# A change to a kernel

A Trainium2 kernel in raw Bass. Each change is traced through the code before it is run; then its result is given, and at the end why.

## The inputs

From the reference program:

~~~python
D_MODEL = 1024
BATCH = 1
SEQ = 256
DEPTH = 1
D_MIX = D_MODEL
D_CONV = D_MIX // 2
D_RET = D_MIX - D_CONV
N_RET_HEADS = 4
RET_HEAD_DIM = D_RET // N_RET_HEADS
CONV_WIDTH = 31
CHUNK = 128
D_FF = ((8 * D_MODEL // 3 + 255) // 256) * 256
D_PLE = 256
ROPE_BASE = 10000.0
EPS = 1e-6
D_IN = 2 * D_CONV + 4 * D_RET
GRID_W = 64
MEM_LEN = 256
HG_HEADS = 8
HG_DIM = 128
HG_WIDTH = HG_HEADS * HG_DIM
HG_CHUNK = 64
NA_HEADS = 8
NA_DIM = 64
NA_WIDTH = NA_HEADS * NA_DIM
NA_KH = 8
NA_KW = 16
CA_HEADS = 4
CA_DIM = 128
CA_WIDTH = CA_HEADS * CA_DIM
N_BRANCH = 3
D_FF_2 = 2816
CONV_W = 3
F_FLOOR = 1e-12
MASK_NEG = -1e30
IN_SIZES = (HG_WIDTH,) * 5 + (NA_WIDTH,) * 3 + (CA_WIDTH,) + (D_MODEL,) * N_BRANCH
IN_COLS = sum(IN_SIZES)
_drawn_inputs = setup_inputs
def setup_inputs(seed=0):
    out = dict(first_inputs(seed))
    for name, value in second_inputs(seed + 1).items():
        if name != "x":
            out[name + "_2"] = value
    return out
def setup_inputs(seed=0):
    import zlib
    import numpy as np
    out = dict(_drawn_inputs(seed))
    spreads = {}
    factors = {'mix_pre_norm': 4.206,
     'conv_dw_b': 4.367,
     'conv_ln_w': 7.924,
     'conv_ln_b': 8.0,
     'mix_post_norm': 7.139,
     'ffn_pre_norm': 7.204,
     'ffn_post_norm': 8.0,
     'ple_post_norm': 27.666,
     'norm_mix_2': 8.0,
     'hg_gnorm_2': 8.0,
     'na_rpb_2': 33.574,
     'mem_norm_2': 21.428,
     'norm_ffn_2': 19.438,
     'conv_b_2': 39.753,
     'norm_final_2': 21.562}
    for name, (base, spread) in spreads.items():
        noise = np.random.default_rng([zlib.crc32(name.encode()), seed]).standard_normal(out[name].shape)
        drawn = base * np.exp(spread * noise) if base else spread * noise
        out[name] = __import__('jax').numpy.asarray(drawn.astype(out[name].dtype))
    for name, factor in factors.items():
        out[name] = (out[name] * factor).astype(out[name].dtype)
    return out
~~~

## The kernel

This version passes the check below. Parts that the changes do not touch are left out, as marked.

~~~python
from contextlib import ExitStack
import numpy as np
import concourse.bass as bass
from concourse import mybir
P = 128
D = 1024
S = 256
KT = D // P
DC = 512
DFF = 2816
FT = DFF // P
CW = 31
# ... lines 13 to 17 left out
HG = 8
NA = 8
CA = 4
RET = 4
# ... lines 22 to 26 left out
PJ = 3
# ... lines 28 to 65 left out
        before = [m for m in RING if m < n and b in filled_banks(m) + read_banks(m)]
# ... lines 67 to 123 left out
def split_target(n):
    return min(NUNITS, (FIRST_BLOCK[n + 1] - 1) // UB + UNITS)
# ... lines 126 to 129 left out
def program(nc, x_tok, mem_tok, pt, wstream, wproj, vecs, gains, consts, rope_tab, decay_tab, rpb, out, toep, uconv):
    ctx = ExitStack()
    with ctx:
        def sb(name, shape):
            return ctx.enter_context(nc.sbuf_tensor(name, [P] + shape, F32))
        def sem(name):
            return ctx.enter_context(nc.semaphore(name))
# ... lines 137 to 158 left out
        rstd = place("rstd", [2 * S])
        std = place("std", [S])
        sums = place("sums", [3, len(TOKEN_NORMS)])
        eps = place("eps", [1])
# ... lines 163 to 202 left out
        v_hg = at(48, "v_hg", 2, D)
        st_hg = at(56, "st_hg", HG, 4 * P)
# ... lines 205 to 210 left out
        o_hg = at(16, "o_hg", HG, S)
        hg_sq = at(24, "hg_sq", HG, S)
        merged = at(24, "merged", KT, S)
        o_hg_s = at(32, "o_hg_s", 2, HG, S, dt=R32)
# ... lines 215 to 220 left out
        gate_hg = sq
# ... lines 222 to 226 left out
        ring = ctx.enter_context(nc.psum_tensor("ring", [P, PJ + 1, 2, S], F32))
        pj = [ring[:, i] for i in range(PJ)]
        st = ring[:, PJ].rearrange("p a s -> p (a s)")
        acc = ctx.enter_context(nc.psum_tensor("acc", [P, 2, D], F32))
        acc4 = acc[:].rearrange("p t (b a s) -> p (t b) a s", b=2, a=2)
        sc = [acc[:, i // 2, 512 * (i % 2):512 * (i % 2) + 512] for i in range(4)]
# ... lines 233 to 262 left out
        hg_hi = sem("hg_hi")
        hg_split = sem("hg_split")
# ... lines 265 to 283 left out
        sc_done = sem("sc_done")
        s_ready = sem("s_ready")
        o_copied = sem("o_copied")
# ... lines 287 to 292 left out
        st_mask = sem("st_mask")
        st_far = sem("st_far")
        st_cross = sem("st_cross")
        hg_squares = sem("hg_squares")
# ... lines 297 to 302 stand in the diff
        toep_load = sem("toep_load")
        toep_sel = sem("toep_sel")
        zero_ready = sem("zero_ready")
        logits_ready = sem("logits_ready")
# ... lines 307 to 317 left out
        dve_chain = sem("dve_chain")
# ... lines 319 to 322 left out
        def col(name, i=0):
            c = VEC[name] + i
            return vec[:, c:c + 1]
        def mat(name, i=0):
            c = CONST[name] + i * P
            return con[:, c:c + P]
# ... lines 329 to 363 left out
        SC_RET, SC_RO = 0, RET
        SC_LEVEL = 2 * RET
        SC_CROSS = SC_LEVEL + 1 + len(LEVELS)
        SC_HGO = SC_CROSS + 4
        def near(lo, n, shift=0):
            v = st_hg[lo:lo + n].rearrange("p a (b c) -> p a b c", c=P)
            return v[:, :, 0:4:3, lo % P + shift:lo % P + shift + n]
        def level_bank(i):
            return sc[(i + 1) % 4]
        SIDE_FILLS = [(name, j) for name, j, _, _ in FILLS if name in ("hi", "hg", "nq", "nk", "nv", "cq")]
        LEVEL_AFTER = {1: 0, 3: 1, 5: 2, 7: 3, 9: 4, 11: 5, 12: 6}
        DIAGONAL_AFTER, CROSS_AFTER = 1, 13
# ... lines 376 to 381 stand in the diff
            return v.bitcast(F32)
        def partners(first, b):
            n = first.shape[-1] * (first.shape[1] if len(first.shape) == 3 else 1)
            return bass.AP(tensor=first.tensor, offset=first.offset,
# ... lines 386 to 388 left out
        def _(sp):
# ... lines 390 to 396 left out
            for n in range(NSLOTS):
# ... lines 398 to 402 left out
                if n == FIRST_BLOCK[fi("mhg", 1)] // 16:
                    sp.wait_ge(toep_row, 16)
                    sp.wait_ge(level_ready, 1 + len(LEVELS))
                    for half in range(2):
                        for hd in range(NA):
                            off = (hd * 15 + 5 - half) * P
                            src = bass.AP(tensor=toep.tensor, offset=toep.offset + off, ap=[[1, 64], [P, 6], [1, 64]])
                            sp.dma_start(toep_t[64 * half:64 * half + 64, hd].rearrange("p (d c) -> p d c", c=64),
# ... lines 411 to 422 left out
                if n == 8:
                    sp.wait_ge(pad_ready, 2)
                    sp.wait_ge(freed["dve"], freed_count(fi("conv", 3), "dve"))
                    rows = bass.AP(tensor=uconv.tensor, offset=uconv.offset,
                                   ap=[[CW + 1 + S, P], [P * (CW + 1 + S), len(PACKED)], [1, CW + 1 + S]])
                    sp.dma_start(rows, conv_in[:, PACKED[0]:PACKED[0] + len(PACKED)]).then_inc(conv_stored, 16)
                if n == 9:
                    sp.wait_ge(conv_stored, 16)
                    for a in range(TAPS):
                        rows = bass.AP(tensor=uconv.tensor, offset=uconv.offset + a,
                                       ap=[[CW + 1 + S, 32], [32 * (CW + 1 + S), len(PACKED) * 4], [1, UW]])
                        sp.dma_start(u4[32 * a:32 * a + 32], rows).then_inc(conv_loaded, 16)
                if n == FIRST_BLOCK[fi("wout")] // 16 + 2:
                    sp.wait_ge(sc_done, SC_RO + RET)
# ... lines 437 to 453 left out
            for p in range(4):
                tt, half = divmod(p, 2)
                sp.wait_ge(out_ready, p + 1)
                sp.dma_start(out[:, tt, 512 * half:512 * half + 512], y_tok[:, tt, 512 * half:512 * half + 512]
# ... lines 458 to 460 left out
        def _(pool):
            chain = [0]
            def link(ins):
                chain[0] += 1
                ins.then_inc(pool_chain, 1)
                return chain[0]
# ... lines 467 to 476 left out
            for i in range(len(PACKED)):
# ... lines 478 to 480 left out
                nc.gpsimd.tensor_tensor(w_conv[:, i], eye, taps, ALU.mult).then_inc(w_conv_ready, 1)
            fed = [0]
            def feed(target):
                for u in range(fed[0], target):
                    if LO_ENGINE[u] == "pool":
                        pool.wait_ge(hi_ready, u + 1)
                        nc.gpsimd.tensor_tensor(w_lo[:, u % UNITS], unit_of_raw(u), as_f32(w_hi[:, u % UNITS]),
                                                ALU.subtract).then_inc(lo_ready["pool"], 1)
                fed[0] = max(fed[0], target)
            feed(ahead_target(fi("mhg", 1)))
            pool.wait_ge(toep_load, 16 * 2 * NA)
            for half in range(2):
                feed(ahead_target(fi("mhg", 1 + 2 * half)))
                pool.wait_ge(lo_ready["pool"], lo_count(fed[0] - 1, "pool"))
                v = toep_t[64 * half:64 * half + 64].rearrange("p a (d c) -> p (a d) c", c=64)
                lo, hi = v[:, :, 16:64], v[:, :, 0:48]
                a = link(nc.gpsimd.affine_select(out=lo, in_=lo, compare_op=ALU.is_ge, fill=-1e30, base=55,
# ... lines 498 to 502 left out
                pool.wait_ge(toep_sel, half + 1)
            feed(NUNITS)
        @block.scalar
        def _(act):
            A = nc.scalar.activation
            chain = [0]
            fed = [0]
            def feed(target):
                for u in range(fed[0], target):
                    if u % 2 == 0:
                        act.wait_ge(slot_ready[(u // 2) % RAW], 16 * (u // 2 // RAW + 1))
                    if u >= UNITS:
                        act.wait_ge(pe_step, unit_step(u - UNITS))
                    nc.scalar.copy(w_hi[:, u % UNITS], unit_of_raw(u)).then_inc(hi_ready, 1)
                fed[0] = max(fed[0], target)
            def mean_square(name, tt, src, spare_out):
                n = NORM[name, tt]
                A(spare_out, src, ACT.Square, scale=1.0 / 32.0, accum_out=sums[:, 0, n:n + 1]).then_inc(mean_ready, 1)
            def deviation(name, tt):
                n = NORM[name, tt]
                act.wait_ge(mean_ready, n + 1)
                A(sums[:, 1, n:n + 1], sums[:, 0, n:n + 1], ACT.Sqrt, bias=eps[:, 0:1]).then_inc(dev_ready, 1)
            def sum_squares(stage, name, tt):
                wait_sum(act, stage, tt)
                mean_square(name, tt, acc[:, tt], q_tok[:, tt])
# ... lines 528 to 532 left out
            def turned_hi(stage, k):
                act.wait_ge(t_turned, 4 * TURNS.index(stage) + k + 1)
                nc.scalar.copy(turned_h(stage, k, 0), turned_bank(stage, k)).then_inc(t_hi, 1)
            def feed_next(stage, count):
                feed(end_unit(stage) + count)
            def root(name, n=S):
# ... lines 539 to 541 left out
                A(std[:, 0:n], st[:, 0:n], ACT.Sqrt, bias=eps[:, 0:1]).then_inc(root_done, 1)
            def prime(func):
                prime.count += 1
                A(spare[:, prime.count:prime.count + 1], spare[:, 0:1], func)
            prime.count = 0
            def level_keys(i):
                b = LEVELS[i]
                act.wait_ge(level_ready, i + 1)
                for half in range(2):
                    dst = k_mix[half].rearrange("p a s -> p (a s)").rearrange("p (n two b) -> p n two b", two=2, b=b)
# ... lines 552 to 561 stand in the diff
            def copy_fill(name, j, dst, func=None, view=None):
                wait_fill(name, j)
                src = bank(name, j)[:]
                if func is None:
                    nc.scalar.copy(dst, src).then_inc(freed["act"], 1)
                else:
                    A(dst, src, func).then_inc(freed["act"], 1)
            act.wait_ge(eps_ready, 2)
            prime(ACT.Sqrt)
# ... lines 571 to 576 left out
            feed(1)
            turned_hi("first", 2)
            turned_hi("first", 3)
            feed(ahead_target(0))
# ... lines 581 to 585 left out
            for j in range(4):
                wait_fill("conv", j)
                wait_gate_slot(act, "conv", j)
                A(gate_tmp[:, gate_slot("conv", j), 0], bank("conv", j)[:, 1], ACT.Sigmoid).then_inc(gate_done, 1)
            act.wait_ge(lb_exp, 1)
            A(lb[:, 1], lb[:, 0], ACT.Exp).then_inc(lb_exp, 1)
# ... lines 592 to 595 left out
            for i, t in enumerate(PACKED):
                act.wait_ge(packed_conv, i + 1)
                A(conv_y[:, t], sc[t][:, 0:S], ACT.Identity, bias=col("dw_b", t)).then_inc(packed_out, 1)
            prime(ACT.Sqrt)
# ... lines 600 to 604 left out
            A(sq[:, 0:4], conv_y[:], ACT.Square).then_inc(sq_ready, 1)
# ... lines 606 to 608 left out
            for j in range(4):
                A(conv_y[:, j], conv_y[:, j], ACT.Silu, bias=col("ln_b", j), scale=col("ln_w", j)).then_inc(mix_full, 1)
            act.wait_ge(s_ready, RET)
            for g in range(2):
                act.wait_ge(mix_full, 2 * g + 2)
                nc.scalar.copy(mix[:, 0, 2 * g:2 * g + 2], conv_y[:, 2 * g:2 * g + 2]).then_inc(mix_hi, 1)
            copy_fill("g", 1, g_ret[:, 2:4], ACT.Silu)
            prime(ACT.Sqrt)
            for hd in range(RET):
                act.wait_ge(sc_done, SC_RO + hd + 1)
                A(sq[:, 4 + hd], sc[hd][:, 0:S], ACT.Square).then_inc(ret_squares, 1)
                nc.scalar.copy(o_ret[:, hd], sc[hd][:, 0:S]).then_inc(o_copied, 1)
            for hd in range(RET):
                act.wait_ge(ret_stat, hd + 1)
                A(ret_inv[:, hd], sc[hd][:, 0:S], ACT.Sqrt, bias=eps[:, 0:1]).then_inc(ret_root, 1)
            copy_fill("memk", 0, mem_k[:, 0:2])
            for g in range(2):
                act.wait_ge(ret_full, g + 1)
                nc.scalar.copy(mix[:, 0, 4 + 2 * g:6 + 2 * g], o_ret[:, 2 * g:2 * g + 2]).then_inc(mix_hi, 1)
            copy_fill("memk", 1, mem_k[:, 2:4])
            prime(ACT.Sqrt)
            def proj_out(k):
                act.wait_ge(proj_done, k + 1)
                nc.scalar.copy(ple_p[:, k // 2, 512 * (k % 2):512 * (k % 2) + 512], flat(bank("proj", k))
                               ).then_inc(freed["act"], 1)
            feed(end_unit("wout"))
# ... lines 635 to 650 left out
            for j in range(23):
                if j < 22:
# ... lines 653 to 655 left out
                    A(gate_tmp[:, gate_slot("ff", j), 0], bank("ff", j)[:, 0], ACT.Silu).then_inc(gate_done, 1)
                if j:
                    wait_read(act, "ff", j - 1)
                    nc.scalar.copy(ff[:, 0, j - 1], prod_tmp[:, (j - 1) % 2]).then_inc(f_hi, 1)
            prime(ACT.Sqrt)
            feed(end_unit("down"))
# ... lines 662 to 671 left out
            feed(end_unit("ple") + 2)
            def ple_gate(tt):
                wait_sum(act, "ple", tt)
                A(y_tok[:, tt], acc[:, tt], ACT.Sigmoid).then_inc(gate_done, 1)
# ... lines 676 to 678 left out
            def memv_out(j):
                act.wait_ge(pe_step, fill_step(fi("memv", j)))
                nc.scalar.copy(mem_v[:, :, 256 * j:256 * j + 256], bank("memv", j)[:]).then_inc(freed["act"], 1)
# ... lines 682 to 686 left out
            prime(ACT.Sqrt)
# ... lines 688 to 702 left out
            for stage, f, k in (("hff", f_f, k_f), ("hfb", f_b, k_b)):
                for j in range(4):
                    wait_fill(stage, j)
                    A(f[:, 2 * j:2 * j + 2], bank(stage, j)[:], ACT.Sigmoid)
                    A(k[:, 2 * j:2 * j + 2], bank(stage, j)[:], ACT.Sigmoid, scale=-1.0).then_inc(freed["act"], 1)
            def diagonal():
                act.wait_ge(sc_done, SC_LEVEL + 1)
                nc.scalar.copy(st_near.rearrange("p a c -> p (a c)"), sc[0][:]).then_inc(st_diag, 1)
            def spread_near():
                act.wait_ge(st_mask, MASKED)
                for lo in range(0, P, 32):
                    nc.scalar.copy(near(lo, 32), st_near[lo:lo + 32].rearrange("p (a b) c -> p a b c", b=2))
            def spread_far(i):
                b = LEVELS[i]
                act.wait_ge(sc_done, SC_LEVEL + 1 + i + 1)
                banks = [sc[2]] if b == 32 else [sc[3], sc[0]]
                heads = HG // len(banks)
                for n, bank_ in enumerate(banks):
                    for lo in range(0, P, b):
                        shift = b if lo % (2 * b) == 0 else -b
                        ins = nc.scalar.copy(near(lo, b, shift)[:, heads * n:heads * n + heads],
                                             bank_[lo:lo + b].rearrange("p (a b c) -> p a b c", b=2, c=b))
                    ins.then_inc(st_far, 1)
            def cross():
                prime(ACT.Sqrt)
                for g in range(4):
                    act.wait_ge(sc_done, SC_CROSS + g + 1)
# ... lines 730 to 745 stand in the diff
            for e, (name, j) in enumerate(SIDE_FILLS):
                if name in ("hi", "nv"):
                    dst = (v_hg if name == "hi" else v_na)[:, :, 256 * j:256 * j + 256]
                    copy_fill(name, j, dst)
                elif name == "hg":
                    copy_fill(name, j, gate_hg[:, 2 * j:2 * j + 2], ACT.Silu)
# ... lines 752 to 755 left out
                if LEVEL_AFTER.get(e) == MASKED:
                    spread_near()
                if LEVEL_AFTER.get(e, 0) >= MASKED:
                    spread_far(LEVEL_AFTER[e])
# ... lines 760 to 768 stand in the diff
                    if HEADS[a][0] == "na":
                        src, scale = probs[:, a % 2, t * S:t * S + S], 1.0
                    else:
                        src, scale = sc[a % 2][:, t * S:t * S + S], float(P) ** -0.5
                    ins = A(probs[:, a % 2, t * S:t * S + S], src, ACT.Exp, bias=soft[:, a % 2, 0, t:t + 1],
                            scale=scale, accum_out=soft[:, a % 2, 1, t:t + 1])
                ins.then_inc(exp_ready, 1)
            def att_turn(a):
# ... lines 777 to 779 left out
                nc.scalar.copy(probs_t[:, a % 2], sc[2][:]).then_inc(pt_ready, 1)
            def att_out(a):
# ... lines 782 to 785 left out
                if kind == "ca":
                    nc.scalar.copy(o_ca[:, 0, i], sc[3][:, 0:S]).then_inc(o_att, 1)
                else:
                    nc.scalar.copy(o_na[:, 0, i // 2], sc[3][:, 0:S]).then_inc(o_att, 1)
            def att_slot(i):
                if i < NHEADS:
                    att_exp(i)
                if 1 <= i <= NHEADS:
                    att_turn(i - 1)
                if 2 <= i < NHEADS + 2:
                    att_out(i - 2)
# ... lines 797 to 810 stand in the diff
            x_squares("wout2", "ffn2", 0)
            feed_next("wout2", 2)
            turned_hi("wout2", 0)
            x_squares("wout2", "ffn2", 1)
# ... lines 815 to 818 left out
            for j in range(24):
                if j < 22:
# ... lines 821 to 824 left out
                    for i in range(2):
                        ins = A(gate_tmp[:, j % 2, i], bank("up", j)[:, i], ACT.Identity,
                                bias=col("conv_b", 22 * i + j), scale=col("conv_w", 44 + 22 * i + j))
                    ins.then_inc(up_lin, 1)
                if 1 <= j <= 22:
                    i = j - 1
                    wait_read(act, "up", i)
                    A(gate_tmp[:, i % 2, 0], gate_tmp[:, i % 2, 0], ACT.Gelu_apprx_tanh).then_inc(gelu_done, 1)
                if j >= 2:
                    act.wait_ge(up_full, j - 1)
                    nc.scalar.copy(ff[:, 0, j - 2], prod_tmp[:, j % 2]).then_inc(f_hi, 1)
            prime(ACT.Sqrt)
            feed(end_unit("down2"))
# ... lines 838 to 840 left out
        def _(dve):
            V = nc.vector
            chain = [0]
            def link(ins):
                chain[0] += 1
                ins.then_inc(dve_chain, 1)
                return chain[0]
            def after(n):
                dve.wait_ge(dve_chain, n)
            def over(v, n):
                return v.unsqueeze(1).to_broadcast([P, n, S])
            def root(name, dst, n=S):
                dve.wait_ge(root_done, ROOTS.index(name) + 1)
                V.reciprocal(dst, std[:, 0:n]).then_inc(stat_read, 1)
                dve.wait_ge(stat_read, STAT[name] + 1)
            fed = [0]
            def feed(target):
                for u in range(fed[0], target):
                    if LO_ENGINE[u] == "dve":
                        dve.wait_ge(hi_ready, u + 1)
                        V.tensor_tensor(w_lo[:, u % UNITS], unit_of_raw(u), as_f32(w_hi[:, u % UNITS]),
                                        ALU.subtract).then_inc(lo_ready["dve"], 1)
                fed[0] = max(fed[0], target)
            def feed_fill(name, j):
                feed(split_target(fi(name, j)))
            def feed_behind(name, j):
                feed(behind_target(fi(name, j)))
            def lo_part(split, full, a, b):
                return V.tensor_tensor(split[:, 1, a:b], full, as_f32(split[:, 0, a:b]), ALU.subtract)
            def feed_next(stage, count):
                feed(end_unit(stage) + count)
            def wait_gain(name):
                dve.wait_ge(load_gain[name], 16)
            def inverse(name, tt):
                n = NORM[name, tt]
                dve.wait_ge(dev_ready, n + 1)
                after(link(V.reciprocal(sums[:, 2, n:n + 1], sums[:, 1, n:n + 1])))
                return sums[:, 2, n:n + 1]
            def sum_scaled(name, tt):
                dve.wait_ge(mean_ready, NORM[name, tt] + 1)
                return link(V.tensor_tensor(y_tok[:, tt], acc[:, tt], gain[name][:], ALU.mult))
            def post_add(name, tt, scaled):
                r = inverse(name, tt)
                after(scaled)
                V.scalar_tensor_tensor(out=x[:, tt], in0=y_tok[:, tt], scalar=r, in1=x[:, tt], op0=ALU.mult,
# ... lines 886 to 889 left out
            def normed(src, name, tt, signal):
                r = inverse(name, tt)
                for half in range(2):
                    c = slice(512 * half, 512 * half + 512)
                    V.scalar_tensor_tensor(out=y_tok[:, tt, c], in0=src[:, tt, c], scalar=r, in1=gain[name][:, c],
                                           op0=ALU.mult, op1=ALU.mult).then_inc(signal, 1)
# ... lines 896 to 903 left out
            V.memset(eps[:], EPS).then_inc(eps_ready, 1)
# ... lines 905 to 915 left out
            def tap(j):
# ... lines 917 to 924 left out
                ins = V.scalar_tensor_tensor(out=conv_y[:, j], in0=src, scalar=weight, in1=conv_y[:, j],
# ... lines 926 to 937 left out
            for j in range(4):
# ... lines 939 to 941 left out
                V.tensor_tensor(conv_in[:, j, CW - 1:CW - 1 + S], bank("conv", j)[:, 0], gate_tmp[:, gate_slot("conv", j), 0],
                                ALU.mult).then_inc(freed["dve"], 1)
# ... lines 944 to 972 left out
            V.tensor_scalar(lb[:, 5], lb[:, 4], -1.0, 1.0, ALU.mult, ALU.add).then_inc(lb_ready, 1)
# ... lines 974 to 979 left out
            V.tensor_copy(rstd[:, S:2 * S], st[:, 0:S]).then_inc(stat_read, 1)
            dve.wait_ge(stat_read, STAT["ln_mean"] + 1)
            V.tensor_tensor(conv_y[:], conv_y[:], over(rstd[:, S:2 * S], 4), ALU.subtract).then_inc(conv_ready, 1)
            root("ln_var", rstd[:, 0:S])
            V.tensor_tensor(conv_y[:], conv_y[:], over(rstd[:, 0:S], 4), ALU.mult).then_inc(conv_ready, 1)
            feed_behind("g", 0)
            for hd in range(RET):
                dve.wait_ge(sc_done, SC_RET + hd + 1)
                V.tensor_tensor(s_ret[:, hd], sc[hd][:, 0:384], decay[:, hd], ALU.mult).then_inc(s_ready, 1)
# ... lines 989 to 992 left out
            def ret_gate(g):
                after(ret_norm.done)
                o = o_ret[:, 2 * g:2 * g + 2]
                V.tensor_tensor(o, o, g_ret[:, 2 * g:2 * g + 2], ALU.mult).then_inc(ret_full, 1)
            def mix_lo(p):
                dve.wait_ge(mix_hi, p + 1)
                full = conv_y[:, 2 * p:2 * p + 2] if p < 2 else o_ret[:, 2 * p - 4:2 * p - 2]
                lo_part(mix, full, 2 * p, 2 * p + 2).then_inc(mix_ready, 1)
# ... lines 1001 to 1040 left out
            for j in range(23):
                if j < 22:
# ... lines 1043 to 1048 left out
                    V.tensor_tensor(prod_tmp[:, j % 2], bank("ff", j)[:, 1], gate_tmp[:, gate_slot("ff", j), 0],
                                    ALU.mult).then_inc(freed["dve"], 1)
# ... lines 1051 to 1068 left out
            def ple_product(tt):
# ... lines 1070 to 1072 left out
                V.tensor_tensor(q_tok[:, tt], y_tok[:, tt], ple_p[:, tt], ALU.mult).then_inc(e_ready, 1)
                dve.wait_ge(e_ready, tt + 1)
                return link(V.tensor_tensor(y_tok[:, tt], q_tok[:, tt], gain["ple_post"][:], ALU.mult))
            scaled = [ple_product(0)]
            feed_next("ple", 3)
            scaled.append(ple_product(1))
# ... lines 1079 to 1090 left out
            for j in range(4):
# ... lines 1092 to 1094 left out
                q_scaled.append(link(V.tensor_scalar(q_s[:, 2 * j:2 * j + 2], q_s[:, 2 * j:2 * j + 2],
                                                     float(P) ** -0.5, None, ALU.mult)))
            k_scaled = []
            for d, (stage, f, k, q) in enumerate((("hff", f_f, k_f, q_f), ("hfb", f_b, k_b, q_b))):
                for j in range(4):
                    feed_fill(stage, j)
                    wait_read(dve, stage, j)
                    two = slice(2 * j, 2 * j + 2)
                    for t in (2 * j, 2 * j + 1):
                        c = d * 8 + t
                        last = link(V.tensor_scalar(f[:, t], f[:, t], lb[:, 5, c:c + 1],
                                                    lb[:, 4, c:c + 1], ALU.mult, ALU.add))
                    for t in (2 * j, 2 * j + 1):
                        c = d * 8 + t
                        scaled = link(V.tensor_scalar(k[:, t], k[:, t], lb[:, 5, c:c + 1], None, ALU.mult))
                    k_scaled.append(scaled)
                    after(last)
                    last = link(V.tensor_scalar(f[:, two], f[:, two], 1e-12, None, ALU.max))
                    if d:
                        after(k_scaled[4 + j])
                        V.tensor_tensor(ksum[:, two], k_f[:, two], k_b[:, two], ALU.add)
                    feed_behind(stage, j)
                    after(max(last, q_scaled[j]))
                    ins = V.tensor_tensor(q[:, two], q_s[:, two], f[:, two], ALU.mult)
            ins.then_inc(level_ready, 1)
            dve.wait_ge(level_ready, 1)
            def masks(i):
                dve.wait_ge(sc_done, SC_LEVEL + 1 + i + 1)
# ... lines 1123 to 1130 left out
            def grow(i):
# ... lines 1132 to 1140 left out
                V.tensor_tensor(qf, qf, bc(fa), ALU.mult)
                V.tensor_tensor(kf, kf, bc(fb_), ALU.mult)
                V.tensor_tensor(qb, qb, bc(bb_), ALU.mult)
                after(link(V.tensor_tensor(kb, kb, bc(ba), ALU.mult)))
                ga, gb = halves(f_fb[:])
                V.tensor_tensor(ga[:, :, 0:1], ga[:, :, 0:1], gb[:, :, 0:1], ALU.mult).then_inc(level_ready, 1)
                dve.wait_ge(level_ready, i + 2)
            for e, (name, j) in enumerate(SIDE_FILLS):
                feed_behind(name, j)
                if e in LEVEL_AFTER:
                    masks(LEVEL_AFTER[e])
# ... lines 1152 to 1175 stand in the diff
                if a == CA:
                    dve.wait_ge(toep_sel, 2)
                if a >= 2:
                    dve.wait_ge(turned, a - 1)
                if HEADS[a][0] == "na":
                    for t in range(2):
                        d0 = (3 - 2 * t - 1) * 64
                        rows = lambda v: v.rearrange("p (r c) -> p r c", c=64)
                        n = link(V.scalar_tensor_tensor(out=rows(probs[:, par, t * S:t * S + S]),
                                                        in0=rows(sc[par][:, t * S:t * S + S]), scalar=64.0 ** -0.5,
                                                        in1=rows(toep_t[:, HEADS[a][1], d0:d0 + S])[:, :, ::-1],
                                                        op0=ALU.mult, op1=ALU.add))
                    after(n)
                    src, scale = probs[:, par], -1.0
                else:
                    src, scale = sc[par][:], -float(P) ** -0.5
                n = link(V.tensor_reduce(soft[:, par, 0], src.rearrange("p (t j) -> p t j", t=2), AX.X, ALU.max))
                after(n)
                V.tensor_scalar(soft[:, par, 0], soft[:, par, 0], scale, None, ALU.mult).then_inc(logits_ready, 1)
            def att_norm(a):
                par = a % 2
                dve.wait_ge(exp_ready, a + 1)
                after(link(V.reciprocal(soft[:, par, 2], soft[:, par, 1])))
                for t in range(2):
                    ins = V.tensor_scalar(probs[:, par, t * S:t * S + S], probs[:, par, t * S:t * S + S],
                                          soft[:, par, 2, t:t + 1], None, ALU.mult)
                ins.then_inc(p_ready, 1)
            def att_lo(a):
                kind, i = HEADS[a]
                if kind == "na" and i % 2 == 0:
                    return
                n = i if kind == "ca" else CA + i // 2
# ... lines 1208 to 1215 stand in the diff
                                ).then_inc(merge_ready, 1)
# ... lines 1217 to 1224 stand in the diff
                gv = gate_tmp[:, gate_slot(name, j), 0]
                if name == "mhg":
                    V.scalar_tensor_tensor(out=merged[:, j], in0=gv, scalar=1.0, in1=yv, op0=ALU.add,
                                           op1=ALU.mult).then_inc(freed["dve"], 1)
                else:
                    if i - 2 >= 16:
                        dve.wait_ge(merge_full, i - 2 - 16 + 1)
                    elif i - 2 >= 8:
                        after(added[i - 2])
                    V.scalar_tensor_tensor(out=prod_tmp[:, i % 2], in0=gv, scalar=1.0, in1=yv, op0=ALU.add,
                                           op1=ALU.mult).then_inc(freed["dve"], 1)
                    wait_read(dve, name, j)
                    if name == "mna":
                        after(added[i - 8])
                    ins = V.tensor_tensor(merged[:, j], merged[:, j], prod_tmp[:, i % 2], ALU.add)
                    if name == "mna":
# ... lines 1241 to 1250 stand in the diff
            feed(end_unit("wout2"))
            wait_gain("ffn2")
            def half_added(tt):
                wait_sum(dve, "wout2", tt)
                V.scalar_tensor_tensor(out=x[:, tt], in0=acc[:, tt], scalar=0.5, in1=x[:, tt], op0=ALU.mult,
# ... lines 1256 to 1266 left out
            for j in range(24):
                if j < 22:
# ... lines 1269 to 1272 left out
                    for i in range(2):
                        t = gate_tmp[:, j % 2, i]
                        ct = 22 * i + j
                        n = link(V.scalar_tensor_tensor(out=t[:, 1:S], in0=b[:, i, 0:S - 1], scalar=col("conv_w", ct),
                                                        in1=t[:, 1:S], op0=ALU.mult, op1=ALU.add))
                    for i in range(2):
                        t = gate_tmp[:, j % 2, i]
                        ct = 22 * i + j
                        if i == 0:
                            after(n)
                        ins = V.scalar_tensor_tensor(out=t[:, 0:S - 1], in0=b[:, i, 1:S], scalar=col("conv_w", 88 + ct),
                                                     in1=t[:, 0:S - 1], op0=ALU.mult, op1=ALU.add)
# ... lines 1285 to 1287 left out
                if 1 <= j <= 22:
# ... lines 1289 to 1292 left out
                    V.tensor_tensor(prod_tmp[:, i % 2], gate_tmp[:, i % 2, 0], gate_tmp[:, i % 2, 1], ALU.mult
                                    ).then_inc(up_full, 1)
            feed(end_unit("down2"))
            wait_gain("final")
            for tt in range(2):
                wait_sum(dve, "down2", tt)
                V.tensor_tensor(x[:, tt], x[:, tt], acc[:, tt], ALU.add).then_inc(x_ready, 1)
                x_normed("down2", "final", tt, out_ready)
        @block.tensor
        def _(pe):
            mm = nc.tensor.matmul
# ... lines 1304 to 1451 left out
            for hd in range(RET):
                mm(sc[hd][:, 0:S], k_raw[:, hd, 0:P], q_raw[:, hd, :], start=True, stop=True)
                mm(sc[hd][:, S:S + P], k_raw[:, hd, P:S], q_raw[:, hd, P:S], start=True, stop=True
                   ).then_inc(sc_done, 1)
            pair("g", 1, h)
            for hd in range(RET):
                pe.wait_ge(s_ready, hd + 1)
                mm(sc[hd][:, 0:S], v_ret[:, 0, hd * P:hd * P + P], s_ret[:, hd, 0:S], start=True, stop=False)
                mm(sc[hd][:, P:S], v_ret[:, 1, hd * P:hd * P + P], s_ret[:, hd, S:S + P], start=False, stop=True
                   ).then_inc(sc_done, 1)
# ... lines 1462 to 1464 left out
            for hd in range(RET):
                pe.wait_ge(ret_squares, hd + 1)
                pe.wait_ge(o_copied, hd + 1)
                mm(sc[hd][:, 0:S], mat("m128"), sq[:, 4 + hd], start=True, stop=True).then_inc(ret_stat, 1)
            tile_out(fill[:, 1], mem_n)
            pair("memk", 1, mem_n)
            def wout_ready(i, tt):
                if tt == 0 and i == 0:
                    pe.wait_ge(ret_root, RET)
# ... lines 1474 to 1476 left out
            def proj(k):
                b = flat(open_fill("proj", k))
                tt, half = divmod(k, 2)
                pe.wait_ge(load_ple, 32)
                for kt in range(2):
                    last = mm(b, p_in[:, kt, tt * P:tt * P + P], w_ple[:, kt, 512 * half:512 * half + 512],
# ... lines 1483 to 1522 left out
            def diagonal():
                pe.wait_ge(level_ready, 1)
                for hd in range(HG):
                    for tt in range(2):
                        c = 32 * (2 * hd + tt)
                        for lo in range(0, P, 32):
                            t = slice(tt * P + lo, tt * P + lo + 32)
                            last = mm(sc[0][lo:lo + 32, c:c + 32], ksum[:, hd, t], q_s[:, hd, t], start=True, stop=True)
                last.then_inc(sc_done, 1)
            def level(i):
# ... lines 1533 to 1539 left out
                for hd in range(HG):
# ... lines 1541 to 1543 left out
                    for tt in range(2):
                        c = w * ((2 * hd + tt) % (512 // w))
                        for lo in range(0, P, w):
# ... lines 1547 to 1554 left out
                            last = mm(out_[lo:lo + w, c:c + w], keys, queries, start=True, stop=True)
                last.then_inc(sc_done, 1)
            def cross():
                pe.wait_ge(level_ready, 1 + len(LEVELS))
                pe.wait_ge(st_mask, MASKED)
                pe.wait_ge(st_far, 3)
                for g in range(4):
                    for a in range(2):
                        hd = 2 * g + a
                        mm(sc[g][:, a * S:a * S + P], tile(k_f, hd, 0), tile(q_f, hd, 1), start=True, stop=True)
# ... lines 1565 to 1587 stand in the diff
                else:
                    pair(name, j, h)
                if e == DIAGONAL_AFTER:
                    diagonal()
                if e in LEVEL_AFTER:
                    level(LEVEL_AFTER[e])
                if e == CROSS_AFTER:
# ... lines 1595 to 1600 stand in the diff
                    if i % 2:
                        return
                    pe.wait_ge(exp_ready, a)
                    for t in range(2):
                        for lo in (0, 64):
                            last = mm(sc[lo // 64][:, t * S:t * S + S], q_na[lo:lo + 64, i // 2, t * P:t * P + P],
                                      k_na[lo:lo + 64, i // 2, :], start=True, stop=True)
                            if t == 1:
# ... lines 1609 to 1615 stand in the diff
                for t in range(2):
                    last = mm(sc[a % 2][:, t * S:t * S + S], q_ca[:, i, t * P:t * P + P], mem_k[:, i, :],
                              start=True, stop=True)
                last.then_inc(scored, 1)
            def att_transpose(a):
# ... lines 1621 to 1623 left out
                for jt in range(2):
                    for t in range(2):
                        last = nc.tensor.transpose(sc[2][:, jt * S + t * P:jt * S + t * P + P],
                                                   probs[:, a % 2, t * S + jt * P:t * S + jt * P + P],
                                                   mat("ident"))
                last.then_inc(turned, 1)
            def att_values(a):
                kind, i = HEADS[a]
                if kind == "na":
# ... lines 1633 to 1636 left out
                    for jt in range(2):
                        for lo in (0, 64):
                            c = (i - 1) * 64 + lo
                            last = mm(sc[3][lo:lo + 64, 0:S], v_na[:, jt, c:c + 64],
# ... lines 1641 to 1648 left out
                for jt in range(2):
                    last = mm(sc[3][:, 0:S], v[:, jt], probs_t[:, a % 2, jt * S:jt * S + S],
                              start=jt == 0, stop=jt == 1)
                last.then_inc(pv_done, 1)
            def att_slot(i):
                if i < NHEADS:
                    att_scores(i)
                if 1 <= i <= NHEADS:
# ... lines 1657 to 1663 stand in the diff
                if name == "mhg":
                    tile_out(b[:, 1], o_hg_s, ready=lambda kt: pe.wait_ge(hg_split, kt // 2 + 1))
                elif name == "mca":
                    pe.wait_ge(att_ready, 4)
                    tile_out(b[:, 1], o_ca, 4)
# ... lines 1669 to 1675 stand in the diff
            stream("wout2", lambda b, i, tt: merged_s[:, b, i, tt * P:tt * P + P], KT, merged_kt)
            for k in range(4):
                turn("wout2", k, y_tok)
                if k == 1:
                    warm(3, st[:, 0:P])
# ... lines 1681 to 1683 left out
def host_layout(inputs):
# ... lines 1685 to 1742 left out
    con.append(np.tile(np.eye(32, dtype=f), (4, 1)))
    for b_ in LEVELS[:MASKED]:
        row, colm = idx[:, None] % 32, idx[None, :32]
        con.append(((row // (2 * b_) == colm // (2 * b_)) & (row // b_ != colm // b_)).astype(f))
    con = np.concatenate(con, axis=1)
    half = P // 2
    freqs = (10000.0 ** (-np.arange(half, dtype=f) / half)).astype(f)
# ... lines 1750 to 1752 left out
    decay = np.zeros((P, RET, 384), np.float64)
    rel = (np.arange(S)[None, :] - idx[:, None]).astype(np.float64)
    for hd in range(RET):
# ... lines 1756 to 1774 left out
def kernel(**inputs):
# ... lines 1776 to 1782 left out
    uconv = nc.dram_tensor("uconv", (len(PACKED) * P, CW + 1 + S), F32, kind="Internal").ap()
# ... lines 1784 to 1787 left out
~~~

## The check

Each version is built for the chip and then run in the instruction-level simulator with its race detector on. The run must end, and the outputs must be finite and agree with the reference within bounds. A version can fail by a data race, a semaphore race, a deadlock, NaN or inf, wrong values, a read of memory that it has not written, or a refusal by the build. The simulator fills memory that was never written with NaN and refuses most reads of bytes that still belong to an earlier tile. The race detector takes semaphore waits and drains, with what follows from them, as order. Queue order serves between TensorE's matmuls and transposes, except in the row-tile case below; on another engine it does not order a compute instruction's write after an earlier compute instruction's read, whatever the distance. It also counts as data races, when nothing orders them, two engines on one PSUM bank and 32-partition quadrant, reads included; two matmuls from different row tiles of one tiling mode into one bank and quadrant; and two Pool instructions in which different Q7 cores both read or both write the same 16 partitions, the cores being counted from each operand's start partition. A wait on an engine's compute instruction covers its earlier compute instructions. Most reads of SBUF or PSUM bytes last written under another tensor's name are refused, padding included.

## Change 1, to the kernel above

~~~diff
--- before.py
+++ after.py
@@ -297,6 +297,7 @@
         hg_stat = sem("hg_stat")
         hg_root = sem("hg_root")
         hg_inv = sem("hg_inv")
+        hg_spread = sem("hg_spread")
         hg_out = sem("hg_out")
         toep_zero = sem("toep_zero")
         toep_row = sem("toep_row")
@@ -376,6 +377,9 @@
         HEADS = [("ca", i) for i in range(CA)] + [("na", i) for i in range(NA)]
         NHEADS = len(HEADS)
         MERGE_FILLS = [(name, j) for name, j, _, _ in FILLS if name in ("mhg", "mna", "mca")]
+        def spread_root(g):
+            banks = acc[:, g % 2].rearrange("p (b c) -> p b c", b=2)
+            return banks[:, :, g // 2 * S:g // 2 * S + S]
         def unit_of_raw(u):
             return raw[:, (u // 2) % RAW, UB * (u % 2):UB * (u % 2) + UB]
         def as_f32(v):
@@ -552,10 +556,10 @@
                     nc.scalar.copy(dst, partners(k_f[:, 4 * half:4 * half + 4], b)).then_inc(mix_keys, 1)
             def wait_fill(name, j, behind=True):
                 n = fi(name, j)
-                feed(split_target(n))
                 side = n - fi("hi", 0)
                 if LEVEL_AFTER.get(side, MASKED) < MASKED:
                     level_keys(LEVEL_AFTER[side])
+                feed(split_target(n))
                 act.wait_ge(pe_step, fill_step(n))
                 if behind:
                     feed(behind_target(n))
@@ -730,16 +734,15 @@
                     nc.scalar.copy(st_hg[:, 2 * g:2 * g + 2, P:3 * P],
                                    sc[g][:].rearrange("p (a b) -> p a b", a=2)).then_inc(st_cross, 1)
             def hg_outputs():
-                for g in range(5):
-                    if g < 4:
-                        act.wait_ge(sc_done, SC_HGO + g + 1)
-                        o = sc[g][:].rearrange("p (a b) -> p a b", a=2)
-                        A(hg_sq[:, 2 * g:2 * g + 2], o, ACT.Square).then_inc(hg_squares, 1)
-                        nc.scalar.copy(o_hg[:, 2 * g:2 * g + 2], o).then_inc(o_copied, 1)
-                    if g:
-                        act.wait_ge(hg_stat, g)
-                        A(hg_sq[:, 2 * g - 2:2 * g], sc[g - 1][:].rearrange("p (a b) -> p a b", a=2), ACT.Sqrt,
-                          bias=eps[:, 0:1]).then_inc(hg_root, 1)
+                for g in range(4):
+                    act.wait_ge(sc_done, SC_HGO + g + 1)
+                    o = sc[g][:].rearrange("p (a b) -> p a b", a=2)
+                    A(hg_sq[:, 2 * g:2 * g + 2], o, ACT.Square).then_inc(hg_squares, 1)
+                    nc.scalar.copy(o_hg[:, 2 * g:2 * g + 2], o).then_inc(o_copied, 1)
+                    if g >= 2:
+                        half = slice((g - 2) * S, (g - 1) * S)
+                        act.wait_ge(hg_stat, g - 1)
+                        A(rstd[:, half], st[:, half], ACT.Sqrt, bias=eps[:, 0:1]).then_inc(hg_root, 1)
             def hg_hi_part(g):
                 act.wait_ge(hg_out, g + 1)
                 nc.scalar.copy(o_hg_s[:, 0, 2 * g:2 * g + 2], o_hg[:, 2 * g:2 * g + 2]).then_inc(hg_hi, 1)
@@ -760,9 +763,9 @@
                 if e == CROSS_AFTER:
                     cross()
                     hg_outputs()
-                if e >= CROSS_AFTER:
-                    hg_hi_part(e - CROSS_AFTER)
-            hg_hi_part(3)
+                if e == CROSS_AFTER + 1:
+                    for g in range(4):
+                        hg_hi_part(g)
             def att_exp(a):
                 act.wait_ge(logits_ready, a + 1)
                 for t in range(2):
@@ -797,14 +800,13 @@
             def merge_split(j):
                 act.wait_ge(merge_full, j + 1)
                 nc.scalar.copy(merged_s[:, 0, j], merged[:, j]).then_inc(merge_hi, 1)
-            att_slot(0)
             for i, (name, j) in enumerate(MERGE_FILLS):
                 wait_fill(name, j)
                 wait_gate_slot(act, name, j)
                 A(gate_tmp[:, gate_slot(name, j), 0], bank(name, j)[:, 0], ACT.Tanh, scale=0.5).then_inc(gate_done, 1)
                 if i >= 17:
                     merge_split(i - 17)
-                att_slot(i + 1)
+                att_slot(i)
             merge_split(7)
             prime(ACT.Sqrt)
             feed(end_unit("wout2"))
@@ -1152,24 +1154,27 @@
                     grow(LEVEL_AFTER[e])
                 if e == CROSS_AFTER:
                     gated = []
-                    for g in range(6):
+                    for g in range(4):
+                        dve.wait_ge(o_copied, RET + g + 1)
+                        o = o_hg[:, 2 * g:2 * g + 2]
+                        gated.append(link(V.scalar_tensor_tensor(out=o, in0=o, scalar=col("gnorm"),
+                                                                 in1=gate_hg[:, 2 * g:2 * g + 2],
+                                                                 op0=ALU.mult, op1=ALU.mult)))
+                        if g >= 2:
+                            half = rstd[:, (g - 2) * S:(g - 1) * S]
+                            dve.wait_ge(hg_root, g - 1)
+                            V.reciprocal(half, half).then_inc(hg_inv, 1)
+                if e == CROSS_AFTER + 1:
+                    for g in range(5):
                         if g < 4:
-                            dve.wait_ge(o_copied, RET + g + 1)
+                            dve.wait_ge(hg_spread, g // 2 + 1)
+                            after(gated[g])
                             o = o_hg[:, 2 * g:2 * g + 2]
-                            gated.append(link(V.scalar_tensor_tensor(out=o, in0=o, scalar=col("gnorm"),
-                                                                     in1=gate_hg[:, 2 * g:2 * g + 2],
-                                                                     op0=ALU.mult, op1=ALU.mult)))
-                        if 1 <= g < 5:
-                            dve.wait_ge(hg_root, g)
-                            root_g = hg_sq[:, 2 * g - 2:2 * g]
-                            V.reciprocal(root_g, root_g).then_inc(hg_inv, 1)
-                            dve.wait_ge(hg_inv, g)
-                            after(gated[g - 1])
-                            o = o_hg[:, 2 * g - 2:2 * g]
-                            V.tensor_tensor(o, o, root_g, ALU.mult).then_inc(hg_out, 1)
-                        if g >= 2:
-                            dve.wait_ge(hg_hi, g - 1)
-                            lo_part(o_hg_s, o_hg[:, 2 * g - 4:2 * g - 2], 2 * g - 4, 2 * g - 2).then_inc(hg_split, 1)
+                            V.scalar_tensor_tensor(out=o, in0=spread_root(g), scalar=4.0, in1=o, op0=ALU.mult,
+                                                   op1=ALU.mult).then_inc(hg_out, 1)
+                        if g:
+                            dve.wait_ge(hg_hi, g)
+                            lo_part(o_hg_s, o_hg[:, 2 * g - 2:2 * g], 2 * g - 2, 2 * g).then_inc(hg_split, 1)
             def att_logits(a):
                 par = a % 2
                 dve.wait_ge(scored, a + 1)
@@ -1208,8 +1213,6 @@
                 o, t = (o_ca, i) if kind == "ca" else (o_na, i // 2)
                 dve.wait_ge(o_att, n + 1)
                 V.tensor_tensor(o[:, 1, t], sc[3][:, 0:S], as_f32(o[:, 0, t]), ALU.subtract).then_inc(att_ready, 1)
-            att_logits(0)
-            att_norm(0)
             def merge_lo(j):
                 dve.wait_ge(merge_hi, j + 1)
                 V.tensor_tensor(merged_s[:, 1, j], merged[:, j], as_f32(merged_s[:, 0, j]), ALU.subtract
@@ -1217,8 +1220,8 @@
             added = {}
             for i, (name, j) in enumerate(MERGE_FILLS):
                 gates[0] += 1
-                if i + 1 < NHEADS:
-                    att_logits(i + 1)
+                if i < NHEADS:
+                    att_logits(i)
                 feed_behind(name, j)
                 wait_gate(gates[0])
                 yv = bank(name, j)[:, 1]
@@ -1241,10 +1244,10 @@
                         ins.then_inc(merge_full, 1)
                     else:
                         added[i] = link(ins)
-                if i + 1 < NHEADS:
-                    att_norm(i + 1)
-                if 2 <= i + 1 < NHEADS + 2:
-                    att_lo(i - 1)
+                if i < NHEADS:
+                    att_norm(i)
+                if 2 <= i < NHEADS + 2:
+                    att_lo(i - 2)
                 if i >= 17:
                     merge_lo(i - 17)
             merge_lo(7)
@@ -1565,23 +1568,35 @@
                         last = mm(sc[g][:, a * S + P:a * S + S], tile(k_b, hd, 1), tile(q_b, hd, 0),
                                   start=True, stop=True)
                     last.then_inc(sc_done, 1)
+            def hg_value(g):
+                pe.wait_ge(st_cross, g + 1)
+                for a in range(2):
+                    hd = 2 * g + a
+                    o = sc[g][:, a * S:a * S + S]
+                    mm(o, v_hg[:, 0, hd * P:hd * P + P], st_hg[:, hd, 0:S], start=True, stop=False)
+                    last = mm(o, v_hg[:, 1, hd * P:hd * P + P], st_hg[:, hd, S:2 * S], start=False, stop=True)
+                last.then_inc(sc_done, 1)
+            def hg_mean(half):
+                pe.wait_ge(hg_squares, 2 * half + 2)
+                for n in range(4):
+                    last = mm(st[32 * n:32 * n + 32, half * S:half * S + S], mat("m128")[:, 0:32],
+                              hg_sq[:, 4 * half + n], start=True, stop=True)
+                last.then_inc(hg_stat, 1)
             def hg_values():
-                for g in range(5):
-                    if g < 4:
-                        pe.wait_ge(st_cross, g + 1)
-                        for a in range(2):
-                            hd = 2 * g + a
-                            o = sc[g][:, a * S:a * S + S]
-                            mm(o, v_hg[:, 0, hd * P:hd * P + P], st_hg[:, hd, 0:S], start=True, stop=False)
-                            last = mm(o, v_hg[:, 1, hd * P:hd * P + P], st_hg[:, hd, S:2 * S], start=False, stop=True)
-                        last.then_inc(sc_done, 1)
-                    if g:
-                        pe.wait_ge(hg_squares, g)
-                        pe.wait_ge(o_copied, RET + g)
-                        for a in range(2):
-                            last = mm(sc[g - 1][:, a * S:a * S + S], mat("m128"), hg_sq[:, 2 * (g - 1) + a],
-                                      start=True, stop=True)
-                        last.then_inc(hg_stat, 1)
+                for g in range(3):
+                    hg_value(g)
+                hg_mean(0)
+                hg_value(3)
+                hg_mean(1)
+            def hg_spread_roots():
+                pe.wait_ge(o_copied, RET + 4)
+                for half in range(2):
+                    pe.wait_ge(hg_inv, half + 1)
+                    for n in range(4):
+                        rows = slice(32 * n, 32 * n + 32)
+                        last = mm(sc[n][:, half * S:half * S + S],
+                                  mat("m128")[rows], rstd[rows, half * S:half * S + S], start=True, stop=True)
+                    last.then_inc(hg_spread, 1)
             for e, (name, j) in enumerate(SIDE_FILLS):
                 if name in ("hi", "nv"):
                     token_pair(name, j, h)
@@ -1595,6 +1610,8 @@
                     cross()
                     wait_read(pe, "hi", 3)
                     hg_values()
+                if e == CROSS_AFTER + 1:
+                    hg_spread_roots()
             def att_scores(a):
                 kind, i = HEADS[a]
                 if kind == "na":
@@ -1609,7 +1626,7 @@
                                 last.then_inc(scored, 1)
                     return
                 if a < 2:
-                    pe.wait_ge(hg_root, 4)
+                    pe.wait_ge(hg_out, 4)
                     wait_read(pe, "cq", 1)
                 else:
                     pe.wait_ge(exp_ready, a - 1)
@@ -1657,7 +1674,6 @@
                     att_transpose(i - 1)
                 if 2 <= i < NHEADS + 2:
                     att_values(i - 2)
-            att_slot(0)
             for i, (name, j) in enumerate(MERGE_FILLS):
                 b = open_fill(name, j)
                 tile_out(b[:, 0], h)
@@ -1669,7 +1685,7 @@
                 else:
                     pe.wait_ge(att_ready, 8)
                     tile_out(b[:, 1], o_na, 4)
-                att_slot(i + 1)
+                att_slot(i)
             def merged_kt(i, tt):
                 if tt == 0:
                     pe.wait_ge(merge_ready, i + 1)
~~~

### Trace

**1. Hunks in order.**
- New semaphore `hg_spread`.
- New helper `spread_root(g)`, a view over two banks of `acc`.
- `wait_fill`: `level_keys` now runs before `feed(split_target(n))`.
- ACT `hg_outputs`: the roots are read from `st` into `rstd` by halves; `hg_root` rises to 2 instead of 4.
- ACT: `hg_hi_part(0..3)` all run at `e == CROSS_AFTER + 1`.
- ACT, DVE and PE: the early `att_slot(0)` / `att_logits(0)` / `att_norm(0)` are removed, and the slot for merge fill `i` becomes `i`.
- DVE: gating and reciprocals (`hg_inv` to 2) stay at e=13. The product with `spread_root(g)` and the lo parts move to e=14.
- PE: `hg_value`, `hg_mean` (four column tiles into `st`), and `hg_spread_roots` (four row tiles into `sc[0..3]`).
- PE `att_scores`: waits on `hg_out` 4 instead of `hg_root` 4.

**2. `wait_fill` order.** For masked levels, `level_keys` waits on `level_ready` i+1, which DVE raises in `grow`. Can the later feed starve DVE? `split_target` is printed, but the constants beneath it are not, so that part cannot be closed in full. The printed lines show no cycle.

**3. `hg_mean`.** For half 0, n=0..3, the stationary operand is `mat("m128")[:, 0:32]` (K=128, M=32). The output is `st[32n:32n+32, 0:256]`, so each matmul has its own quadrant and column tile. Heads 0 to 3 land at partitions 0, 32, 64 and 96, each row holding the mean. Half 1 uses columns 256:512 of the same bank. Its `start=True` clears bits but not data, and nothing accumulates there, so half 0's values survive.

**4. Does the half-1 mean collide with ACT's read of half 0 in the `st` bank?** PE runs `hg_mean(1)` after `pe.wait_ge(hg_squares, 4)`. ACT's order is: square g=2, copy, `act.wait_ge(hg_stat, 1)`, Sqrt of `st[:, 0:256]`, then square g=3, which brings `hg_squares` to 4. That wait covers the earlier Sqrt. Closed by `pe.wait_ge(hg_squares, 2 * half + 2)`. The half-1 Sqrt waits for `hg_stat` 2, after the last write of `hg_mean(1)` to `st`.

**5. `rstd` and the reciprocals.** `rstd` is `[P, 512]` F32. ACT writes both halves, on all 128 partitions, before DVE reads them: `dve.wait_ge(hg_root, g - 1)` gives 1 at g=2 and 2 at g=3. DVE then inverts in place and raises `hg_inv` to 1 and 2. PE reads after `hg_inv` 1 and 2. No read precedes its writer.

**6. Arithmetic of the spread.** `mat("m128")[rows]` is 32 rows, whose constant is taken as 1/128 because the same matrix forms means of 128 elsewhere. The contraction gives 32/128 = 1/4 of the reciprocal root on all 128 partitions, and `scalar=4.0` restores it. Head 4·half+n sits in `sc[n]`, columns half·256. For g=3 (heads 6 and 7), `spread_root` takes `acc[:, 1]`, banks `sc[2]` and `sc[3]`, columns 256:512, which is half 1 with n=2 and 3. The mapping agrees, and both shapes are `[P, 2, 256]`. DVE has one PSUM input and one SBUF input, which is legal.

**7. Row tiles in the spread.** Row tile n writes only bank `sc[n]`, in both halves, so no two row tiles of this mode share a bank. The overwrite of ACT's source banks is closed by `pe.wait_ge(o_copied, RET + 4)`, which covers all squares and copies.

**8. Does DVE's read of half 0 overlap PE's write of half 1?** PE's loop is: half 0 waits `hg_inv` 1, four matmuls, the last raises `hg_spread` to 1; half 1 waits `hg_inv` 2, four matmuls into `sc[0..3][:, 256:512]`, then `hg_spread` is 2. The increment sits inside the half loop.

DVE's trips at e=14:
- g=0: `dve.wait_ge(hg_spread, g // 2 + 1)` waits for 1, then reads `sc[0]` and `sc[1]`, columns 0:256.
- g=1: again waits for 1, reads `sc[2]` and `sc[3]`, columns 0:256.
- g=2, 3: wait for 2.

At g=0 and g=1, the half-1 matmuls write the same four banks on all four quadrants. The columns are disjoint, but the Trainium skill's PSUM page says any two engines on one bank × quadrant collide, whatever the address, and that the hardware does not arbitrate.

**9. Does any other line order these two?** For PE after DVE, half 1 would need a wait on `hg_out` or on a later increment that follows from it. It waits only for `hg_inv` 2, which DVE raised at e=13, before these reads. For DVE after PE, the read would need `hg_spread` 2 or a later PE increment. `after(gated[g])` is DVE's own chain. `feed_behind` at e=14 precedes the block and waits on `hi_ready`; the body of `behind_target` is left out. The printed PE fill for e=14 stands before `hg_spread_roots`, and no printed line makes that feed depend on a PE step after the spread. At g=1, `dve.wait_ge(hg_hi, 1)` stands after that trip's product and depends on `hg_out` 1 through ACT. So the accesses are unordered. Since `hg_inv` is normally 2 already, half 1 follows half 0 directly while DVE is released.

**10. Attention slots.** `att_scores` with a<2 waits for `hg_out` 4, after every DVE read of `spread_root`, so the banks are free for scores. At merge fill 0 PE finishes `tile_out` (needing `hg_split` up to 4) before `att_slot(0)`. DVE's `att_logits(0)` waits for `scored` 1, which follows that fill. ACT's `att_exp(i)` follows `wait_fill` i and waits for `logits_ready` i+1, raised before DVE's `wait_gate`. `att_lo(3)` comes at i=5 and `att_lo(11)` at i=13. The third group starts at i=16 and the second at 8, so the `att_ready` waits of 4 and 8 can be met. No cycle appears.

**11. e=14 cycle check.** ACT waits for `hg_out` from DVE, DVE for `hg_spread` from PE, and PE for `hg_inv` and `o_copied` from e=13. The chain ends there; DVE also waits for `hg_hi` from ACT, but `hg_hi` g needs `hg_out` g, raised one trip earlier, so it is not circular.

**12. Weighing.** The arithmetic, shapes and waits elsewhere hold on the printed lines. The fault is the pair in step 8: DVE reading half 0 of `sc[0..3]` after `hg_spread` 1, against PE writing half 1 of the same banks after `hg_inv` 2. The race detector should report a PSUM bank conflict there before any value is compared.

Verdict before the run: it fails with a data race (chance of passing: 7 in 100).

### Result

The version failed with a data race.

~~~text
PsumBankConflict: PSUM bank conflict (core 0): DVE READ(acc) and the earlier PE WRITE(acc) both use PSUM bank 4, partitions 0-31, and nothing orders them: the earlier instruction is PE instruction #3953 and engine DVE is only synchronized with PE instructions through #3952.
Prior Instruction I-8360 :  PE Matmult wait:S[hg_inv]>=2 out=[dt.float32@acc_set+256:[[2048, 128], [1, 256]]] in=[dt.float32@rstd_58_set+256:[[512, 32], [1, 256]], dt.float32@con_57_set+256:[[576, 32], [1, 128]]] start_tensor_calc=True stop_tensor_calc=True tile_size=(32, 128) tile_position=(0, 0) 
Current Instruction I-3324 : DVE TensorScalarPtr wait:S[dve_chain]>=149 out=[dt.float32@o_hg_109_set:[[2048, 128], [1, 512]]] in=[dt.float32@acc_set:[[2048, 128], [512, 2], [1, 256]], 4, dt.float32@o_hg_109_set:[[2048, 128], [1, 512]]] op0=AluOpType.mult reverse0=False op1=AluOpType.mult reverse1=False apply_transpose=False is_tensor_scalar_addr=False is_scalar_tensor_tensor=True is_tensor_tensor_scan=False negate_second_output=False  update:S[hg_out]++1
~~~

## Trying a fix

Step 8 found this fault. The earlier PE instruction #3953, waiting for `hg_inv` 2, writes `acc` from column 256 on row tile 0; the DVE read raising `hg_out` is synchronized only through #3952. Every product must wait until `hg_spread` is 2, because each half uses all four banks.

~~~diff
--- before.py
+++ after.py
@@ -1168,5 +1168,5 @@
                     for g in range(5):
                         if g < 4:
-                            dve.wait_ge(hg_spread, g // 2 + 1)
+                            dve.wait_ge(hg_spread, 2)
                             after(gated[g])
                             o = o_hg[:, 2 * g:2 * g + 2]
~~~

`hg_spread` reaches 2 on the last half-1 matmul, so the wait covers all eight writes before any DVE read. The second increment needs `hg_inv` 2 and four copies, all from e=13, so no cycle arises. Later scores already wait for `hg_out` 4. The remaining risk is a fault after this point, in the shifted attention slots or in reused memory whose placement is left out; the printed waits there look complete. Chance of passing: 85 in 100.

The patched version passed the check.

The run confirms that the patch cures the fault in the simulator; it was not run on a chip. It gives up the overlap of the half-1 spread with the first two products. Only g=0 and g=1 were exposed, since g=2 and g=3 already waited for 2. For those two the "must" in "Every product must wait until `hg_spread` is 2" is too strict: PE could instead have held the half-1 matmuls until both products were done.

## Why change 1 failed

The deciding rule, in the check, the message and the Trainium skill's PSUM page alike, is that two engines may not share a bank and quadrant unordered, even at disjoint columns. Before the change DVE took the roots from `hg_sq` in SBUF, where ACT had put them, so these products read no PSUM bank. On a chip an overlap would raise `PSUM_COLLISION` and mostly corrupt the read; no such run was made.

The trace in hindsight. Steps 8 and 9 decided it, and both hold. One point of step 2 is false: `level_keys(0)` waits for `level_ready` 1, which the last `q` product raises before any `grow`; `grow(i)` raises only the later counts. This does not touch the verdict.

Recounted: `hg_squares` 4 does follow the first Sqrt on ACT (step 4), and 32/128 times 4.0 gives 1 (step 6).

Some steps leaned on left-out lines: step 2 on the constants under `split_target`, step 6 on the value of `m128`, step 9 on `behind_target`, step 10 on the order of `FILLS`. The failure settles step 9. The patched version settles the deadlock and scale doubts of steps 2, 6, 10 and 11 in the simulator only.

To carry over. When a result is released in halves by a semaphore, check whether the producer's next half writes the same PSUM banks and quadrants that the consumer of the first half reads; disjoint columns do not separate them.
